# A change to a kernel

A Trainium2 kernel in Tile. Each change is traced through the code before it is run; then its result is given, and at the end why.

## The inputs

From the reference program:

~~~python
D_MODEL = 2048
BATCH = 1
SEQ = 256
DEPTH = 1
CHUNK = 64
D_BRANCH = D_MODEL // 2
HEAD_DIM = 64
RWKV_HEADS = D_BRANCH // HEAD_DIM
ATTN_HEADS = D_BRANCH // HEAD_DIM
LORA_DECAY = 64
LORA_ICLR = 64
DECAY_SCALE = 0.606531
PAST_CHUNKS = 8
PAST = PAST_CHUNKS * CHUNK
BAND = (PAST_CHUNKS + 1) * CHUNK
REL_CLIP = 256
N_BRANCH = 2
NORM_EPS = 1e-6
GN_EPS = 64e-5
IN_SIZES = (D_BRANCH,) * 8 + (D_MODEL,) * 2
D_IN = sum(IN_SIZES)
_first_inputs = first_inputs
_narrow_inputs = first_inputs
N_HEADS = 16
HEAD_DIM_2 = 128
N_KV_HEADS = 4
KV_REP = N_HEADS // N_KV_HEADS
D_ATTN = N_HEADS * HEAD_DIM_2
D_KV = N_KV_HEADS * HEAD_DIM_2
IDX_HEADS = 8
IDX_DIM = 64
TOPK_MAX = 256
Q_BLOCK = 128
SGU_CHUNK = 128
SGU_GROUPS = 16
D_SGU = D_MODEL
SGU_GROUP_DIM = D_SGU // SGU_GROUPS
D_FF = 4 * D_MODEL
REL_BUCKETS = 32
REL_MAX_DIST = 128
EPS = 1e-6
N_BRANCHES = 2
_first_inputs_2 = second_inputs
_narrow_inputs_2 = second_inputs
MIX_WIDTH = D_MODEL
POOL_WIDTH = MIX_WIDTH // 2
def setup_inputs(seed=0):
    out = dict(first_inputs(seed))
    for name, value in second_inputs(seed + 1).items():
        if name != "x":
            out[name + "_2"] = value
    for name, value in third_inputs(seed + 2).items():
        if name != "x":
            out[name + "_3"] = value
    return out
def setup_inputs(seed=0):
    import zlib
    import numpy as np
    out = dict(_drawn_inputs(seed))
    spreads = {}
    factors = {'rel_bias_2': 8.0,
     'norm1_g_2': 8.0,
     'sgu_ln_g_2': 8.0,
     'sgu_ln_b_2': 8.0,
     'sgu_b_2': 8.0,
     'norm2_g_2': 5.285}
    for name, (base, spread) in spreads.items():
        noise = np.random.default_rng([zlib.crc32(name.encode()), seed]).standard_normal(out[name].shape)
        drawn = base * np.exp(spread * noise) if base else spread * noise
        out[name] = __import__('jax').numpy.asarray(drawn.astype(out[name].dtype))
    for name, factor in factors.items():
        out[name] = (out[name] * factor).astype(out[name].dtype)
    return out
~~~

## The kernel

This version passes the check below. Parts that the changes do not touch are left out, as marked.

~~~python
# ... lines 1 to 4 stand in the diff
from concourse import mybir
F32 = mybir.dt.float32
F32R = mybir.dt.float32r
AF = mybir.ActivationFunctionType
ALU = mybir.AluOpType
AX = mybir.AxisListType
S, D = 256, 2048
EPS = 1e-6
NEG = -1e30
_VECS = [
    ("pre_norm_g", 16), ("post_norm_g", 16), ("mu_r", 8), ("mu_k", 8), ("mu_v", 8),
    ("mu_w", 16), ("mu_a", 16), ("w0", 8), ("a0", 8), ("k_k", 8), ("k_a", 8), ("r_k", 8),
    ("ln_x_g", 8), ("ln_x_b", 8), ("b_m0", 16), ("b_m1", 16),
    ("norm1_g_2", 16), ("sgu_ln_g_2", 16), ("sgu_ln_b_2", 16), ("norm2_g_2", 16), ("final_g_2", 16),
    ("norm_mix_g_3", 16), ("pool_scale_3", 8), ("pool_out_norm_g_3", 8),
# ... lines 20 to 43 left out
class Builder:
# ... lines 45 to 55 left out
        self.bgs, self.evq, self.after = [], [], {}
        self.st = {}
    def Q(self, name, shape=None, dt=F32):
        return self.quart.tile([128, 4, 256] if shape is None else shape, dt, name=name, tag="q")
    def X(self, name, shape, dt=F32):
        return self.tmp.tile(shape, dt, name=name, tag="x", bufs=5)
    def T(self, name="t", shape=None, dt=F32):
        return self.tmp.tile([128, 256] if shape is None else shape, dt, name=name, tag="t", bufs=12)
    def SM(self, shape, name="s"):
        return self.tmp.tile(shape, F32, name=name, tag="s", bufs=12)
    def PS(self, name="pbg"):
        return self.pb.tile([128, 512], F32, name=name, tag="bg")
    def newFM(self, name, n):
        return FM([self.Q(name) for _ in range(n // 4)])
    def newHL(self, name, n):
        return HL([self.Q(name, [128, 2, 512], F32R) for _ in range(n // 2)])
    def vec(self, name, i):
        c, _ = VCOL[name]
# ... lines 74 to 77 left out
    def constants(self):
# ... lines 79 to 82 left out
        self.ident = c.tile([128, 128], F32, name="ident")
        nc.gpsimd.memset(self.ident, 0.0)
        nc.gpsimd.affine_select(out=self.ident, in_=self.ident, pattern=[[-1, 128]],
# ... lines 86 to 88 left out
        nc.scalar.copy(c.tile([128, 1], F32, name="warm"), self.ones1)
        self.mhalf = c.tile([128, 32], F32, name="mhalf")
        nc.gpsimd.memset(self.mhalf, -0.5)
    def bg(self, gen):
        self.bgs.append([gen, 0])
# ... lines 94 to 127 left out
    def start(self, gen):
        if gen is not None and not next(gen, True):
            self.evq.append([gen, 0])
    def run(self, panels):
# ... lines 132 to 135 left out
        def load(upto):
            while loaded[0] < min(upto, 2 * n):
# ... lines 138 to 144 left out
                else:
                    src = p.w[p.c0 // p.ncols, (p.k0 + k) // p.half]
                    self.nc.sync.dma_start(t, src.rearrange("p (k c) -> p k c", c=p.ncols))
                self.after.pop(u, lambda: None)()
                loaded[0] += 1
        def cut(i, u):
# ... lines 151 to 153 left out
            hs, ls = split.setdefault(i, ([], []))
# ... lines 155 to 157 left out
            self.nc.scalar.copy(hi, t)
            self.nc.vector.tensor_tensor(lo, t, hi.bitcast(F32), op=ALU.subtract)
            hs.append(hi)
            ls.append(lo)
# ... lines 162 to 164 left out
        ps = {}
        nt = 1
        mm = self.nc.tensor.matmul
        for i, (p, g) in enumerate(groups):
# ... lines 169 to 171 left out
            hs, ls = split.pop(i)
            if g == 0:
                nt = (nt + 1) % 2 if p.mode == "T" else 1
                ps = {}
# ... lines 176 to 184 left out
            for j, tag in units:
                if g == 0:
                    ps[j] = self.pm.tile([128, 512], F32, name="pm", tag=tag)
                out = ps[j]
                for kk in range(p.kg):
                    hi, lo = hs[kk // p.half][:, kk % p.half, :], ls[kk // p.half][:, kk % p.half, :]
# ... lines 191 to 193 left out
                    if p.mode == "F":
                        c = slice(j * 128, (j + 1) * 128)
                        mm(out, hi[:, c], a, start=st, stop=False, skip_group_check=True)
                        mm(out[:, 256:512], lo[:, c], a[:, 0:256], start=False, stop=en, skip_group_check=True)
                    else:
# ... lines 199 to 201 left out
                        mm(o, ah, hi, start=st, stop=False, skip_group_check=True)
                        mm(o, ah, lo, start=False, stop=False, skip_group_check=True)
                        mm(o, al, hi, start=False, stop=en, skip_group_check=True)
# ... lines 205 to 213 left out
    def sum_halves(self, p):
        nc = self.nc
        a = self.T("ev")
        nc.scalar.copy(a, p[:, 256:512])
# ... lines 218 to 221 left out
    def split_act(self, dst, src):
        self.nc.scalar.copy(dst[:, 0:256], src)
        yield
        self.nc.vector.tensor_tensor(dst[:, 256:512], src, dst[:, 0:256].bitcast(F32), op=ALU.subtract)
    def scaled_split(self, dst, src, g):
        self.nc.scalar.activation(dst[:, 0:256], src, AF.Copy, scale=g)
        yield
        self.nc.vector.scalar_tensor_tensor(dst[:, 256:512], src, g, dst[:, 0:256].bitcast(F32),
                                            op0=ALU.mult, op1=ALU.subtract)
    def now(self, gen):
        for _ in gen:
            pass
    def sum_sq(self, accs):
        p = self.PS("pst")
# ... lines 236 to 240 left out
    def rstd(self, sums, n, eps=EPS):
        nc = self.nc
        ms = self.SM([128, 2], "ms")
        nc.vector.tensor_scalar(ms, sums, 1.0 / n, eps, op0=ALU.mult, op1=ALU.add)
        rt = self.const.tile([128, 2], F32, name="rt", tag="rt", bufs=6)
        nc.gpsimd.tensor_tensor(rt, ms, self.mhalf[:, 0:2], op=ALU.pow)
        return rt
    def bcast_psum(self, rt):
        p = self.PS("pbc")
        for t in range(2):
            self.nc.tensor.matmul(p[:, t * 128:(t + 1) * 128], rt[:, t:t + 1].to_broadcast([128, 128]),
                                  self.ident, start=True, stop=True)
        return p[:, 0:256]
    def bcast_tok(self, rt):
        rb = self.const.tile([128, 256], F32, name="rb", tag="rb", bufs=4)
        self.nc.scalar.copy(rb, self.bcast_psum(rt))
# ... lines 257 to 304 stand in the diff
        nc, c = self.nc, self.const
        m = self.mask1 = c.tile([128, 128], F32, name="mask1", tag="c128b")
        nc.gpsimd.memset(m, 1.0)
        for o in (0, 64):
            for cc, op in ((0, ALU.is_gt), (64, ALU.is_ge)):
                v = m[o:o + 64, cc:cc + 64]
                nc.gpsimd.affine_select(out=v, in_=v, pattern=[[1, 64]], compare_op=op, fill=0.0,
                                        base=0, channel_multiplier=-1)
        rm = self.rmask = c.tile([128, 256], F32, name="rmask", tag="c256a")
        nc.gpsimd.memset(rm, 1.0)
        nc.gpsimd.memset(rm[:, 0:256:64], 0.0)
        bo = self.bones = c.tile([128, 128], F32, name="bones", tag="c128a")
        nc.gpsimd.memset(bo, 0.0)
        nc.gpsimd.memset(bo[0:64, 0:64], 1.0)
        nc.gpsimd.memset(bo[64:128, 64:128], 1.0)
# ... lines 320 to 327 left out
    def input_norm(self, x, gname, hl, key):
# ... lines 329 to 334 left out
        acc = self.Q("acc")
        for q, t in enumerate(x.t):
# ... lines 337 to 339 left out
            else:
                sq = self.Q("sq")
# ... lines 342 to 344 left out
    def load_x(self, name, between=False):
        tiles = [self.Q(name) for _ in range(4)]
# ... lines 347 to 354 left out
    def block1(self):
# ... lines 356 to 359 left out
        self.bg(task)
# ... lines 361 to 371 left out
        self.bg(norm())
# ... lines 373 to 386 left out
        def to_tm(key):
            def f(j, p):
                r = self.need("r1")[0]
                if j == 0:
                    st[key] = self.Q(key, [128, 2, 512])
# ... lines 392 to 394 left out
        def bias(hh, s, p):
            g = hh // 4
            if g not in bt:
                t = bt[g] = self.Q("b1", [128, 4, 256])
                nc.sync.dma_start(t, a["bias1"][:, g * 4:(g + 1) * 4, :])
                nc.gpsimd.memset(t[0:64, :, 192:256], NEG)
            yield 2
            t = bt[g][:, hh % 4, :]
            nc.vector.tensor_tensor(s[:, 0:128], p[:, 0:128], t[:, 128:256], op=ALU.add)
            nc.vector.tensor_tensor(s[:, 128:384], p[:, 128:384], t, op=ALU.add)
        def att(hf):
            def rows(x):
                return lambda hh: st[x % hf][(hh // 2) % 4][(hh % 2) * 64:(hh % 2) * 64 + 64, :]
            def v(hh, t):
                return st["vt%d" % hf][:, t, (hh % 8) * 64:(hh % 8) * 64 + 64]
            def out(i, p):
                if i == 4 * hf:
                    st["ao%d" % hf] = self.newFM("ao", 4)
                nc.scalar.copy(st["ao%d" % hf][i % 4], p)
            yield from self.wait_tiles("q%d" % hf, "k%d" % hf)
            yield from self.attention(list(range(hf * 8, hf * 8 + 8)), rows("q%d"), rows("k%d"), v, bias, 64, out)
            st["att%d" % hf] = True
        def qkv(hf):
            c = 512 * hf
            for key, col, ri in (("q%d" % hf, 4096 + c, 2), ("k%d" % hf, 5120 + c, 1)):
                P.append(Panel(W, col, 512, 16, act, to_fm(key, 0, ri), pre=alloc(key, 4)))
            P.append(Panel(W, 6144 + c, 512, 16, act, to_tm("vt%d" % hf), mode="T",
                           post=(lambda hf=hf: self.bg(att(hf)))))
        def lora_load(t, k):
            nc.sync.dma_start(t[:, :, 0:128], a["w1a1"][0, k // 4].rearrange("p (k c) -> p k c", c=128))
            for name, c in (("mu_w", 0), ("mu_a", 64)):
                m = VCOL[name][0] + k
                nc.gpsimd.tensor_tensor(t[:, :, 128 + c:192 + c], t[:, :, c:c + 64],
                                        self.vecs[:, m:m + 4][:, :, None].to_broadcast([128, 4, 64]), op=ALU.mult)
            nc.gpsimd.tensor_tensor(t[:, :, 0:128], t[:, :, 0:128], t[:, :, 128:256], op=ALU.subtract)
        def lora_evac(j, p):
# ... lines 431 to 435 left out
            else:
# ... lines 437 to 440 left out
                w2 = st["w2"] = self.Q("w2", [128, 1024])
# ... lines 442 to 456 left out
        def rkv(hf):
            for n, c in (("r", 0), ("k", 1024), ("v", 2048)):
                key = "p%s%d" % (n, hf)
                P.append(Panel(W, c + 512 * hf, 512, 16, act, mixed(key, n, hf), pre=alloc(key, 4),
                               post=(lambda: self.bg(self.rwkv(hf))) if n == "v" else None))
        qkv(0)
        P.append(Panel(None, 0, 256, 16, act, lora_evac, load=lora_load))
        rkv(0)
        qkv(1)
        for hf in range(2):
            key = "za%d" % hf
            P.append(Panel(W, 7168 + 512 * hf, 512, 16, act, to_fm(key), pre=alloc(key, 4),
                           post=(lambda: self.bg(ya())) if hf else None))
        def ya():
# ... lines 471 to 479 left out
            for i in range(8):
                if i % 2 == 0:
                    st["yah"].t += self.newHL("yah", 2).t
                self.bg(ya_tile(i))
# ... lines 484 to 492 left out
        def ua_evac(q):
            def f(j, p):
# ... lines 495 to 497 left out
                nc.scalar.copy(a_, p[:, 256:512])
# ... lines 499 to 502 left out
        for q in range(4):
            P.append(Panel(a["w_branch_attn"], 512 * q, 512, 8, lambda kt: self.get("yah", kt), ua_evac(q),
                           pre=start_ua if not q else None))
        def ma_evac(q):
            def f(j, p):
# ... lines 508 to 510 left out
                nc.scalar.activation(s, s, AF.Sigmoid, bias=self.vec("b_m1", 4 * q + j))
# ... lines 512 to 515 left out
        for q in range(4):
            P.append(Panel(W, 10240 + 512 * q, 512, 16, act, ma_evac(q)))
        for hf in range(2):
# ... lines 519 to 524 left out
            P.append(Panel(W, 3072 + 512 * hf, 512, 16, act, to_fm(key), pre=alloc(key, 4),
                           post=lambda silu=silu: self.bg(silu())))
        def mr_evac(q):
            def f(j, p):
# ... lines 529 to 535 left out
                nc.scalar.activation(st["mr"][4 * q + j], s, AF.Sigmoid, bias=self.vec("b_m0", 4 * q + j))
# ... lines 537 to 552 left out
        for q in range(4):
            P.append(Panel(W, 8192 + 512 * q, 512, 16, act, mr_evac(q)))
        for q in range(4):
            P.append(Panel(a["w_branch_rwkv"], 512 * q, 512, 8, yr_act, ur_evac(q)))
# ... lines 557 to 560 left out
        def o_evac(q):
            def f(j, p):
# ... lines 563 to 566 left out
                nc.scalar.copy(a_, p[:, 256:512])
# ... lines 568 to 574 left out
        for q in range(4):
            P.append(Panel(a["w_out"], 512 * q, 512, 16, lambda kt: self.get("mg", kt), o_evac(q),
# ... lines 577 to 602 left out
    def rwkv(self, hf):
# ... lines 604 to 609 left out
        for i in range(0, 4, 2):
            pw, pa = self.PS("pw"), self.PS("pa")
            for u in range(2):
                f = slice((f0 + i + u) * 128, (f0 + i + u + 1) * 128)
                o = slice(u * 256, (u + 1) * 256)
                nc.tensor.matmul(pw[:, o], w2[0:64, f], lo[0:64, :], start=True, stop=True)
                nc.tensor.matmul(pa[:, o], w2[64:128, f], lo[64:128, :], start=True, stop=True)
            yield 2
            for u in range(2):
                o = slice(u * 256, (u + 1) * 256)
                nc.scalar.activation(sg[i + u], pw[:, o], AF.Sigmoid, bias=self.vec("w0", f0 + i + u))
                nc.scalar.activation(aa[i + u], pa[:, o], AF.Sigmoid, bias=self.vec("a0", f0 + i + u))
        yield from self.wait_tiles(*("p%s%d" % (n, hf) for n in "rkv"))
        r, k, v = (st["p%s%d" % (n, hf)] for n in "rkv")
        yield 2
        sq = []
        for i in range(4):
            sq.append(self.T("sq"))
            nc.scalar.activation(sq[i], k[i], AF.Square, scale=self.vec("k_k", f0 + i))
            yield
        yield 2
        pss = self.PS("pss")
        pv = pss[:, 0:16].rearrange("p (t h) -> p t h", t=2)
        for i in range(4):
            for t in range(2):
                nc.tensor.matmul(pv[:, t, 2 * i:2 * i + 2], sq[i][:, t * 128:(t + 1) * 128], self.hones,
                                 start=True, stop=True)
# ... lines 637 to 644 stand in the diff
        AR = [self.Q("AR", [128, 2, 4, 128]) for _ in range(2)]
        BK = [self.Q("BK", [128, 2, 4, 128]) for _ in range(2)]
        DC = self.tmp.tile([128, 4, 4], F32, name="DC", tag="DC", bufs=2)
        def operands(i):
            g = f0 + i
            a_, b_ = AR[i // 2][:, i % 2], BK[i // 2][:, i % 2]
            cs = self.T("cs")
            nc.vector.tensor_tensor_scan(cs, self.rmask, sg[i], 0.0, op0=ALU.mult, op1=ALU.add)
            ka = self.T("ka")
# ... lines 654 to 663 stand in the diff
            nc.scalar.activation(E[:, :, 1:65], c4(cs), AF.Exp, scale=-dec)
            nc.scalar.activation(cs, cs, AF.Exp, scale=dec)
            ku = self.T("ku")
            nc.vector.scalar_tensor_tensor(ku, k[i], self.vec("k_k", g), pk[:, 0:256], op0=ALU.mult, op1=ALU.mult)
            nc.vector.tensor_tensor(k[i], ka, k[i], op=ALU.mult)
            yield 2
            nc.gpsimd.tensor_tensor(ka, ku, aa[i], op=ALU.mult)
            nc.gpsimd.tensor_copy(DC[:, i, :], E[:, :, 64])
            nc.vector.scalar_tensor_tensor(a_[:, :, 0:64], c4(ku), -1.0, E[:, :, 0:64], op0=ALU.mult, op1=ALU.mult)
            nc.vector.tensor_tensor(a_[:, :, 64:128], c4(r[i]), E[:, :, 1:65], op=ALU.mult)
            yield
            nc.vector.scalar_tensor_tensor(ku, r[i], self.vec("r_k", g), k[i], op0=ALU.mult, op1=ALU.mult)
            for s, b0, k0 in ((slice(0, 64), 64, 0), (slice(64, 128), 0, 64)):
                nc.gpsimd.tensor_tensor(b_[s, :, b0:b0 + 64], c4(ka)[s], c4(cs)[s], op=ALU.mult)
                nc.gpsimd.tensor_tensor(b_[s, :, k0:k0 + 64], c4(k[i])[s], c4(cs)[s], op=ALU.mult)
            yield 3
            pk = self.PS("pbo")
            nc.tensor.matmul(pk[:, 0:256], self.bones, ku, start=True, stop=True)
            yield 2
            nc.vector.tensor_tensor(r[i], pk[:, 0:256], v[i], op=ALU.mult)
            st[("ops", hf, i)] = True
        for i in range(4):
            self.bg(operands(i))
# ... lines 687 to 690 left out
        ar = lambda i, c: AR[i // 2][:, i % 2, c, :]
        bk = lambda i, c: BK[i // 2][:, i % 2, c, :]
        LT = self.Q("LT", [128, 4, 4, 64])
        mU = self.mask1[:, 0:64][:, None, :].to_broadcast([128, 8, 64])
        for c in (0, 2):
            p = self.PS("pLT")
            for cc in range(2):
                for i in range(4):
                    o = slice((4 * cc + i) * 64, (4 * cc + i + 1) * 64)
                    A, B = ar(i, c + cc), bk(i, c + cc)
# ... lines 701 to 712 left out
        LD, X = self.Q("LD", [64, 1024]), self.Q("X", [64, 1024])
        nc.sync.dma_start(LD, d1)
        nc.gpsimd.memset(X, 0.0)
        nc.gpsimd.memset(X[:, 0:1024:33], 1.0)
        yield 8
        X3 = X.rearrange("p (t j) -> p t j", t=32)
        count = 0
        for s in range(31):
# ... lines 721 to 723 left out
            nc.vector.tensor_tensor(t3, LD[:, s * 32 + s + 1:s * 32 + 32][:, :, None].to_broadcast([64, n, m]),
                                    X3[:, s:s + 1, 0:m].to_broadcast([64, n, m]), op=ALU.mult)
# ... lines 726 to 733 left out
        nc.sync.dma_start(d2, X)
        Zt = self.Q("Zt", [64, 1024])
# ... lines 736 to 738 left out
        Z = self.Q("Z", [128, 4, 4, 64])
        nc.gpsimd.memset(Z, 0.0)
        X1 = self.X("X1", [128, 16, 32])
        Zf = Z.rearrange("p c i t -> p (c i) t")
# ... lines 743 to 750 left out
        T1 = self.X("T1", [128, 16, 32])
        p = self.PS("pT1")
# ... lines 753 to 755 left out
                                 X1[o:o + 32, u, :], start=True, stop=True)
        yield 2
        for o in (32, 96):
            nc.scalar.copy(T1[o:o + 32], p[o:o + 32, :].rearrange("p (u j) -> p u j", u=16))
        yield 3
        p = self.PS("pX21")
        for u in range(16):
            for o in (0, 64):
                nc.tensor.matmul(p[o:o + 32, u * 32:(u + 1) * 32], T1[o + 32:o + 64, u, :],
                                 Zf[o + 32:o + 64, u, 32:64], start=True, stop=True)
        yield 2
        for o in (0, 64):
            nc.vector.tensor_copy(Zf[o:o + 32, :, 32:64], p[o:o + 32, :].rearrange("p (u t) -> p u t", u=16))
        Pt, BT, UV = {}, {}, {}
# ... lines 770 to 831 stand in the diff
                    t = self.T("St", [128, 4, 64])
                    nc.vector.tensor_tensor(t, i4(pS), Sp, op=ALU.add)
# ... lines 834 to 849 stand in the diff
                yield from gram(c + 1)
        while not (all(("gn", hf, c) in st for c in range(4)) and "zs%d" % hf in st):
            yield
        yh = st["yr%d" % hf] = self.newHL("yrh", 4)
        def finish(i):
            t = self.T("yt")
            nc.scalar.activation(t, v[i], AF.Identity, scale=self.vec("ln_x_g", f0 + i), bias=self.vec("ln_x_b", f0 + i))
            yield 2
            nc.gpsimd.tensor_tensor(t, t, bv[i], op=ALU.add)
            nc.gpsimd.tensor_tensor(t, t, st["zr%d" % hf][i], op=ALU.mult)
            yield 2
            yield from self.split_act(yh[i], t)
            yh.ready.add(i)
        for i in range(4):
            self.bg(finish(i))
            yield
    def group_norm(self, y, out, key):
        nc = self.nc
        s = self.SM([128, 4], "gs")
        nc.vector.tensor_reduce(out=s, in_=y, axis=AX.X, op=ALU.add)
        nc.vector.tensor_scalar(s, s, 1.0 / 64, None, op0=ALU.mult)
        yc = self.T("yc", [128, 4, 64])
        nc.vector.tensor_tensor(yc, y, s[:, :, None].to_broadcast([128, 4, 64]), op=ALU.subtract)
        q = self.T("yq", [128, 4, 64])
        nc.scalar.activation(q, yc, AF.Square)
        yield 2
        s2 = self.SM([128, 4], "gs2")
        nc.vector.tensor_reduce(out=s2, in_=q, axis=AX.X, op=ALU.add)
        nc.vector.tensor_scalar(s2, s2, 1.0 / 64, 64e-5, op0=ALU.mult, op1=ALU.add)
        rs = self.SM([128, 4], "grs")
        nc.gpsimd.tensor_tensor(rs, s2, self.mhalf[:, 0:4], op=ALU.pow)
        yield 2
# ... lines 882 to 893 stand in the diff
        def f():
            yield 5
            sq = sums()
            yield 2
            rt = self.rstd(sq, n)
            yield 3
            rb = self.bcast_tok(rt)
            rq = None
            if scale is not None:
                rq = self.const.tile([128, 256], F32, name="rq", tag="rb", bufs=4)
                nc.scalar.mul(rq, rb, scale)
            if square:
                rq = self.const.tile([128, 256], F32, name="rq", tag="rb", bufs=4)
                nc.scalar.activation(rq, rb, AF.Square)
            self.st[key] = (rt, rb, rq)
        self.bg(f())
    def acc_sq(self, accs, x, i, n, scale=None, last=1):
        nc = self.nc
        kw = {} if scale is None else {"scale": scale}
        if i == 0:
            accs.append(self.newacc())
# ... lines 915 to 918 left out
        if i >= n - last:
            accs.append(s)
# ... lines 921 to 925 left out
    def add_to_x(self, x, p):
        nc = self.nc
        a = self.T("ev")
        nc.scalar.copy(a, p[:, 256:512])
# ... lines 930 to 933 left out
    def ff(self, w1, w2, h, rkey, done):
# ... lines 935 to 951 left out
        def down(d, q):
            def f(j, p):
# ... lines 954 to 960 left out
                if d == 3:
                    yield
                    yield from done(4 * q + j)
# ... lines 964 to 967 left out
        for d in range(4):
            for q in range(4):
                P.append(Panel(w1, 2048 * d + 512 * q, 512, 16, lambda kt: self.get(h, kt), up(d, q)))
            for q in range(4):
                P.append(Panel(w2, 512 * q, 512, 16, lambda kt, d=d: hact(d, kt), down(d, q), k0=16 * d))
# ... lines 973 to 981 left out
    def block2(self, start):
# ... lines 983 to 999 left out
        P.append(Panel(W, 3072, 512, 16, act, to_fm("qi"), pre=begin))
        def kw_evac(j, p):
            st["ix"] = self.Q("ix")
# ... lines 1003 to 1005 left out
            self.bg(self.topk())
        P.append(Panel(a["w_ix_2"], 0, 128, 16, act, kw_evac))
        for q in range(4):
            P.append(Panel(W, 512 * q, 512, 16, act, to_fm("q2", 4 * q, 2)))
        P.append(Panel(W, 2048, 512, 16, act, to_fm("k2")))
        def v_evac(j, p):
            if j == 0:
                st["vt2"] = self.Q("vt2", [128, 2, 512])
            nc.scalar.activation(st["vt2"][:, j, :], p, AF.Copy, scale=st["r2"][0][:, j:j + 1])
        bt = {}
        def bias(hh, s, p):
            g = hh // 4
            if g not in bt:
                bt[g] = self.Q("b2", [128, 4, 256])
                nc.sync.dma_start(bt[g], a["bias2"][:, g * 4:(g + 1) * 4, :])
            t = bt[g][:, hh % 4, :]
            nc.gpsimd.tensor_tensor(s[:, 0:128], t[:, 128:256], st["sel0"], op=ALU.add)
            nc.gpsimd.tensor_tensor(s[:, 128:384], t, st["sel1"], op=ALU.add)
            yield 3
            nc.vector.tensor_tensor(s, s, p[:, 0:384], op=ALU.add)
        def att():
            while "sel1" not in st:
                yield
            def out(hh, p):
                nc.scalar.copy(st["q2"][hh], p)
            yield from self.wait_tiles("q2", n=16)
            yield from self.wait_tiles("k2")
            yield from self.attention(list(range(16)), lambda hh: st["q2"][hh], lambda hh: st["k2"][hh // 4],
                                      lambda hh, t: st["vt2"][:, t, (hh // 4) * 128:(hh // 4 + 1) * 128],
                                      bias, 128, out)
            st["att2"] = True
        P.append(Panel(W, 2560, 512, 16, act, v_evac, mode="T", post=lambda: self.bg(att())))
        def vs_evac(q):
            def f(j, p):
# ... lines 1040 to 1042 left out
                if j == 0:
                    st["vs"].append(self.Q("vs", [128, 2, 512]))
                nc.scalar.activation(st["vs"][q][:, j, :], p, AF.Gelu_apprx_tanh, scale=st["r2"][0][:, j:j + 1],
                                     accum_out=st["vsum"][:, j, q:q + 1])
            return f
        for q in range(4):
            P.append(Panel(V, 2048 + 512 * q, 512, 16, act, vs_evac(q), mode="T",
                           post=(lambda: self.bg(self.mixing())) if q == 3 else None))
# ... lines 1051 to 1091 left out
        for q in range(4):
            P.append(Panel(V, 512 * q, 512, 16, act, us_evac(q)))
        for q in range(4):
            P.append(Panel(V, 6144 + 512 * q, 512, 16, act, gb_evac(q)))
        for q in range(4):
            P.append(Panel(V, 4096 + 512 * q, 512, 16, act, ga_evac(q)))
# ... lines 1098 to 1113 left out
        for q in range(4):
            P.append(Panel(a["w_out_2"], 512 * q, 512, 16, lambda kt: self.get("mg2", kt), o_evac(q)))
        return P
    def topk(self):
# ... lines 1118 to 1121 left out
        p = self.PS("pki")
        for o in (0, 64):
            nc.tensor.matmul(p[o:o + 64, 0:256], self.ident[0:64, 0:64], ix[0:64, 0, :], start=True, stop=True)
        pt = self.PS("pwi")
        for t in range(2):
            nc.tensor.transpose(pt[:, t * 128:(t + 1) * 128], ix[:, 0, t * 128:(t + 1) * 128], self.ident)
        yield
        nc.scalar.copy(ix[:, 1, :], p[:, 0:256])
        wt = self.SM([128, 2, 8], "wt")
        nc.scalar.mul(wt, pt[:, 0:256].rearrange("p (t c) -> p t c", t=2)[:, :, 64:72], (8 ** -0.5) * (64 ** -0.5))
        yield
        for t in range(2):
            nk = 128 * (t + 1)
            sc = ix[:, 2 + t, 0:nk]
            cm = self.cmask[:, 256 - nk:256]
            for hp in range(4):
                pp = []
                for u in range(2):
                    p = self.PS("pix")
                    o = slice(u * 64, u * 64 + 64)
                    nc.tensor.matmul(p[:, 0:nk], qi[hp][o, t * 128:(t + 1) * 128], ix[o, 1, 0:nk], start=True, stop=True)
                    pp.append(p)
                yield
                rl = [self.T("rl") for _ in range(2)]
# ... lines 1146 to 1148 left out
                for u in range(2):
                    hh = 2 * hp + u
                    nc.vector.scalar_tensor_tensor(sc, rl[u][:, 0:nk], wt[:, t, hh:hh + 1], sc if hh else cm,
                                                   op0=ALU.mult, op1=ALU.add)
        for t in range(2):
            nk = 128 * (t + 1)
            w = ix[:, 2 + t, 0:nk]
            for i in range(8):
                m8 = self.SM([128, 8], "m8")
# ... lines 1158 to 1169 left out
    def mixing(self):
# ... lines 1171 to 1173 left out
        mu = self.SM([128, 2], "mu")
        nc.vector.tensor_reduce(out=mu, in_=st["vsum"], axis=AX.X, op=ALU.add, negate=True)
        nc.vector.tensor_scalar(mu, mu, 1.0 / D, None, op0=ALU.mult)
        sq = self.SM([128, 2, 4], "vsq")
        for q in range(4):
            for t in range(2):
                s = self.X("vsq", [128, 512])
                nc.scalar.activation(s, vs[q][:, t, :], AF.Square, bias=mu[:, t:t + 1], accum_out=sq[:, t, q:q + 1])
            yield
        var = self.SM([128, 2], "var")
        nc.vector.tensor_reduce(out=var, in_=sq, axis=AX.X, op=ALU.add)
        rt = self.rstd(var, D)
        yield
        for q in range(4):
            ws = self.X("ws", [128, 4, 128])
            nc.sync.dma_start(ws, a["sguT"][:, 4 * q:4 * q + 4, :])
            nc.gpsimd.affine_select(out=ws, in_=ws, pattern=[[0, 4], [1, 128]], compare_op=ALU.is_ge, fill=0.0,
                                    base=0, channel_multiplier=-1)
            bs = self.X("bs", [128, 4, 128])
            src = a["sgu_b"][4 * q:4 * q + 4, :]
            nc.sync.dma_start(bs, bass.AP(tensor=src.tensor, offset=src.offset, ap=[[0, 128], [128, 4], [1, 128]]))
# ... lines 1195 to 1200 left out
            pr = self.PS("prs")
            nc.tensor.matmul(pr, self.ones, ws.rearrange("p g t -> p (g t)"), start=True, stop=True)
            rs = self.X("rsum", [128, 512])
            nc.scalar.copy(rs, pr)
            yield
            for g in range(4):
                fm = 4 * q + g
                p = self.PS("pmx")
                for t in range(2):
                    nc.tensor.matmul(p[:, t * 128:(t + 1) * 128], vs[q][:, t, g * 128:(g + 1) * 128], ws[:, g, :],
                                     start=True, stop=True)
                o = self.T("off")[:, 0:128]
                nc.vector.scalar_tensor_tensor(o, rs[:, g * 128:(g + 1) * 128], self.vec("sgu_ln_b_2", fm), bs[:, g, :],
                                               op0=ALU.mult, op1=ALU.add)
                yield
                nc.vector.scalar_tensor_tensor(mix[g].rearrange("p (c t) -> p c t", c=2),
                                               p[:, 0:256].rearrange("p (c t) -> p c t", c=2),
                                               self.vec("sgu_ln_g_2", fm), o[:, None, :].to_broadcast([128, 2, 128]),
                                               op0=ALU.mult, op1=ALU.add)
                st[("mix", fm)] = True
    def block2_ff(self):
        st, a = self.st, self.aps
        nc = self.nc
        def done(f):
# ... lines 1225 to 1236 left out
            if f == 15:
                self.bg(self.two_norms())
        return self.ff(a["w_ff1_2"], a["w_ff2_2"], "h2", "rf2", done)
    def two_norms(self):
# ... lines 1241 to 1246 left out
        s2 = self.SM([128, 2], "s2")
# ... lines 1248 to 1266 left out
    def block3(self):
# ... lines 1268 to 1280 left out
        def to_tm(key):
            def f(j, p):
                self.need("r3")
                if j == 0:
                    st[key] = self.Q(key, [128, 2, 512])
# ... lines 1286 to 1288 left out
        def bias(hh, s, p):
            g = hh // 4
            if g not in bt:
                bt[g] = self.Q("b3", [128, 4, 256])
                nc.sync.dma_start(bt[g], a["bias3"][:, g * 4:(g + 1) * 4, :])
            yield 2
            t = bt[g][:, hh % 4, :]
            nc.vector.tensor_tensor(s[:, 0:128], p[:, 0:128], t[:, 128:256], op=ALU.add)
            nc.vector.tensor_tensor(s[:, 128:384], p[:, 128:384], t, op=ALU.add)
        def att(hf):
            q, k, v = (st["%s3%d" % (n, hf)] for n in "qkv")
            def out(hh, p):
                if hh == 0:
                    st["ah"], st["acca"] = HL([]), []
                if hh % 2 == 0:
                    st["ah"].t += self.newHL("ah", 2).t
                self.start(finish(hh, p))
            def finish(hh, p):
                o = self.T("ao")
                nc.scalar.copy(o, p)
# ... lines 1309 to 1315 left out
            yield from self.attention(list(range(4 * hf, 4 * hf + 4)), lambda hh: q[hh % 4], lambda hh: k[hh % 4],
                                      lambda hh, t: v[:, t, (hh % 4) * 128:(hh % 4 + 1) * 128], bias, 128, out)
            st["att3%d" % hf] = True
        for hf in range(2):
            P.append(Panel(W, 512 * hf, 512, 16, act, to_fm("u3%d" % hf),
                           post=(lambda hf=hf: self.bg(self.pool(hf)))))
        for hf in range(2):
            c = 512 * hf
            P.append(Panel(W, 1024 + c, 512, 16, act, to_fm("q3%d" % hf, 2)))
            P.append(Panel(W, 2048 + c, 512, 16, act, to_fm("k3%d" % hf)))
            P.append(Panel(W, 3072 + c, 512, 16, act, to_tm("v3%d" % hf), mode="T",
                           post=(lambda hf=hf: self.bg(att(hf)))))
# ... lines 1328 to 1349 left out
        for part, fn in ((0, lambda kt: self.get("ph", kt)), (1, lambda kt: self.get("ah", kt))):
            for q in range(4):
                P.append(Panel(a["w_out_3"], 512 * q, 512, 8, fn, o_evac(part, q), k0=8 * part))
        return P
    def pool(self, hf):
# ... lines 1355 to 1358 left out
        pw = self.Q("pw", [128, 2, 2, 256])
        nc.sync.dma_start(pw, a["pool_w"][2 * hf:2 * hf + 2].rearrange("g (k p) f -> p g k f", p=128))
# ... lines 1361 to 1364 left out
        for gg in range(2):
# ... lines 1366 to 1369 left out
            while n < w:
                t = self.X("win", [128, 2, 256])
# ... lines 1372 to 1375 left out
            f = self.SM([128, 2, 16], "first")
            nc.vector.tensor_tensor(f, s[:, :, 0:16], st["inv"][:, g, :][:, None, :].to_broadcast([128, 2, 16]), op=ALU.mult)
            d = self.X("d", [128, 2, 256])
# ... lines 1379 to 1381 left out
            for ft in range(2):
                p = self.PS("ppl")
                for k in range(2):
                    nc.tensor.matmul(p[:, 0:256], pw[:, gg, k, ft * 128:(ft + 1) * 128], d[:, k, :],
# ... lines 1386 to 1401 left out
    def block3_ff(self):
        nc, st, a = self.nc, self.st, self.aps
        def done(f):
# ... lines 1405 to 1410 left out
        return self.ff(a["w_up_3"], a["w_down_3"], "h4", "r4", done)
# ... lines 1412 to 1414 left out
    def output(self):
# ... lines 1416 to 1421 left out
        for q, x in enumerate(st["x"].t):
            o = self.aps["out"][q].rearrange("p (k t) -> p k t", k=4)
            for k in (slice(0, 2), slice(2, 4)):
                nc.vector.tensor_tensor(x[:, k, :], x[:, k, :], rb[:, None, :].to_broadcast([128, 2, 256]), op=ALU.mult)
                (nc.sync if k.start else nc.scalar).dma_start(o[:, k, :], x[:, k, :])
def program(ctx, tc, aps):
# ... lines 1428 to 1430 left out
    b.run(b.block1() + b.block2(lambda h: b.bg(b.residual(h, "norm1_g_2", "r2"))) + b.block2_ff()
# ... lines 1432 to 1449 left out
def host_layout(i):
    c = np.ascontiguousarray
    o = {"xT": _tiles(i["x"][0].T, 256, 512)[0]}
    src = {
# ... lines 1454 to 1458 left out
    cols = [(src[n] if n in src else i[n][0]).reshape(w, 128).T for n, (_, w) in VCOL.items()]
    o["vecs"] = c(np.concatenate(cols, axis=1))
# ... lines 1461 to 1467 left out
    o["w1a1"] = _tiles(np.concatenate([i["w1"][0], i["a1"][0]], axis=1), 128, 512)
    o["w2a2"] = c(np.concatenate([i["w2"][0], i["a2"][0]], axis=0))
# ... lines 1470 to 1480 left out
def kernel(**inputs):
    import concourse.bacc as bacc
    import concourse.tile as tile
    from concourse.bass_utils import run_bass_kernel_spmd
# ... lines 1485 to 1493 left out
~~~

## The check

Each version is built for the chip and then run in the instruction-level simulator with its race detector on. The run must end, and the outputs must be finite and agree with the reference within bounds. A version can fail by a data race, a semaphore race, a deadlock, NaN or inf, wrong values, a read of memory that it has not written, or a refusal by the build. The simulator fills memory that was never written with NaN and refuses most reads of bytes that still belong to an earlier tile. Tile gives a tile its slot at its first write; tiles of one tag take their slots in the order in which the code first writes them, while other ready work may be reordered; a deadlock over slots is found when the kernel is built.

## Change 1, to the kernel above

~~~diff
--- before.py
+++ after.py
@@ -1,4 +1,5 @@
 import math
+from itertools import zip_longest
 from contextlib import ExitStack
 import numpy as np
 import concourse.bass as bass
@@ -257,48 +258,56 @@
         return rb
     def attention(self, heads, q, k, v, bias, dim, out):
         nc = self.nc
-        pvs, done = {}, []
-        def head(h):
-            p = self.PS("psc")
-            qa, ka = q(h), k(h)
-            nc.tensor.matmul(p[:, 0:128], qa[:, 0:128], ka[:, 0:128], start=True, stop=True)
-            nc.tensor.matmul(p[:, 128:384], qa[:, 128:256], ka, start=True, stop=True)
-            s = self.X("sc", [128, 384])
-            yield from bias(h, s, p)
-            mx = self.SM([128, 2], "mx")
-            nc.vector.tensor_reduce(out=mx[:, 0:1], in_=s[:, 0:128], axis=AX.X, op=ALU.max, negate=True)
-            nc.vector.tensor_reduce(out=mx[:, 1:2], in_=s[:, 128:384], axis=AX.X, op=ALU.max, negate=True)
-            yield 2
-            sm = self.SM([128, 2], "sm")
-            nc.scalar.activation(s[:, 0:128], s[:, 0:128], AF.Exp, bias=mx[:, 0:1], accum_out=sm[:, 0:1])
-            nc.scalar.activation(s[:, 128:384], s[:, 128:384], AF.Exp, bias=mx[:, 1:2], accum_out=sm[:, 1:2])
-            yield 2
-            rs = self.SM([128, 2], "rs")
-            nc.vector.reciprocal(rs, sm)
-            nc.gpsimd.tensor_scalar(s[:, 0:128], s[:, 0:128], rs[:, 0:1], None, op0=ALU.mult)
-            nc.gpsimd.tensor_scalar(s[:, 128:384], s[:, 128:384], rs[:, 1:2], None, op0=ALU.mult)
+        done = []
+        def unit(hs):
+            ps = [self.PS("psc") for _ in hs]
+            for a in (0, 128):
+                for h, p in zip(hs, ps):
+                    qa, ka = q(h), k(h)
+                    nc.tensor.matmul(p[:, a:2 * a + 128], qa[:, a:a + 128], ka[:, 0:a + 128], start=True, stop=True)
+            ss = [self.X("sc", [128, 384]) for _ in hs]
+            for b in zip_longest(*(bias(h, s, p) for h, s, p in zip(hs, ss, ps))):
+                yield max(n or 1 for n in b)
+            mxs = []
+            for s in ss:
+                mx = self.SM([128, 2], "mx")
+                mxs.append(mx)
+                nc.vector.tensor_reduce(out=mx[:, 0:1], in_=s[:, 0:128], axis=AX.X, op=ALU.max, negate=True)
+                nc.vector.tensor_reduce(out=mx[:, 1:2], in_=s[:, 128:384], axis=AX.X, op=ALU.max, negate=True)
+            yield 2
+            sms = []
+            for s, mx in zip(ss, mxs):
+                sm = self.SM([128, 2], "sm")
+                sms.append(sm)
+                nc.scalar.activation(s[:, 0:128], s[:, 0:128], AF.Exp, bias=mx[:, 0:1], accum_out=sm[:, 0:1])
+                nc.scalar.activation(s[:, 128:384], s[:, 128:384], AF.Exp, bias=mx[:, 1:2], accum_out=sm[:, 1:2])
+            yield 2
+            for s, sm in zip(ss, sms):
+                rs = self.SM([128, 2], "rs")
+                nc.vector.reciprocal(rs, sm)
+                nc.gpsimd.tensor_scalar(s[:, 0:128], s[:, 0:128], rs[:, 0:1], None, op0=ALU.mult)
+                nc.gpsimd.tensor_scalar(s[:, 128:384], s[:, 128:384], rs[:, 1:2], None, op0=ALU.mult)
             yield 3
-            p = self.PS("ptr")
-            nc.tensor.transpose(p[:, 0:128], s[:, 0:128], self.ident)
-            nc.tensor.transpose(p[:, 128:256], s[:, 128:256], self.ident)
-            nc.tensor.transpose(p[:, 256:384], s[:, 256:384], self.ident)
-            yield 2
-            nc.scalar.copy(s, p[:, 0:384])
-            yield 2
-            if dim == 128 or h % 2 == 0:
-                pvs[h * dim // 128] = self.PS("ppv")
-            pv = pvs[h * dim // 128]
-            o = pv[(h * dim) % 128:(h * dim) % 128 + dim, 0:256]
-            nc.tensor.matmul(o, v(h, 0), s[:, 0:256], start=True, stop=False, skip_group_check=True)
-            nc.tensor.matmul(o[:, 128:256], v(h, 1), s[:, 256:384], start=False, stop=True,
-                             skip_group_check=True)
-            if dim == 128 or h % 2:
+            for s in ss:
+                p = self.PS("ptr")
+                for c in range(0, 384, 128):
+                    nc.tensor.transpose(p[:, c:c + 128], s[:, c:c + 128], self.ident)
                 yield 2
-                out(h * dim // 128, pv[:, 0:256])
-            done.append(h)
-        for h in heads:
-            self.bg(head(h))
-            yield 3
+                nc.scalar.copy(s, p[:, 0:384])
+            yield 2
+            pv = self.PS("ppv")
+            os = [pv[(h * dim) % 128:(h * dim) % 128 + dim, 0:256] for h in hs]
+            for h, s, o in zip(hs, ss, os):
+                nc.tensor.matmul(o, v(h, 0), s[:, 0:256], start=True, stop=False, skip_group_check=True)
+            for h, s, o in zip(hs, ss, os):
+                nc.tensor.matmul(o[:, 128:256], v(h, 1), s[:, 256:384], start=False, stop=True, skip_group_check=True)
+            yield 2
+            out(hs[0] * dim // 128, pv[:, 0:256])
+            done.extend(hs)
+        n = 128 // dim
+        for i in range(0, len(heads), n):
+            self.bg(unit(heads[i:i + n]))
+            yield 3 * n
         while len(done) < len(heads):
             yield
     def block1_constants(self):
@@ -637,8 +646,11 @@
         yield 2
         mn = self.SM([128, 16], "mn")
         nc.vector.tensor_scalar(mn, pss[:, 0:16], 1e-24, None, op0=ALU.max)
-        rn = self.SM([128, 2, 8], "rn")
-        nc.gpsimd.tensor_tensor(rn.rearrange("p t h -> p (t h)"), mn, self.mhalf[:, 0:16], op=ALU.pow)
+        rn = self.SM([128, 16], "rn")
+        nc.gpsimd.tensor_tensor(rn, mn, self.mhalf[:, 0:16], op=ALU.pow)
+        yield
+        rx = self.Q("rx", [128, 2, 512])
+        nc.gpsimd.tensor_copy(rx.rearrange("p t (h n) -> p (t h) n", n=64), rn[:, :, None].to_broadcast([128, 16, 64]))
         yield 5
         while hf and "sub0" not in st:
             yield
@@ -654,10 +666,9 @@
             nc.scalar.activation(ka, aa[i], AF.Identity, scale=self.vec("k_a", g), bias=self.one_minus[:, 24 + g:25 + g])
             pk = self.PS("pkk")
             for t in range(2):
-                for u in range(2):
-                    nc.tensor.matmul(pk[u * 64:u * 64 + 64, t * 128:(t + 1) * 128],
-                                     rn[:, t, 2 * i + u:2 * i + u + 1].to_broadcast([128, 64]), self.ident,
-                                     start=True, stop=True)
+                nc.tensor.matmul(pk[:, t * 128:(t + 1) * 128],
+                                 rx[:, t, i * 128:(i + 1) * 128], self.ident,
+                                 start=True, stop=True)
             E = self.X("E", [128, 4, 65])
             nc.gpsimd.memset(E[:, :, 0:1], 1.0)
             yield 2
@@ -770,62 +781,82 @@
         def gram(c):
             P_ = Pt[c] = self.Q("P", [128, 2, 4, 128])
             m = self.mask1[:, None, :].to_broadcast([128, 4, 128])
+            ps = [self.PS("pgr") for _ in range(2)]
+            for i in range(4):
+                for par in range(2):
+                    o = slice(par * 64, par * 64 + 64)
+                    nc.tensor.matmul(ps[par][:, i * 128:(i + 1) * 128], bk(i, c)[o, :], ar(i, c)[o, :],
+                                     start=True, stop=True)
+            yield
             for par in range(2):
-                o = slice(par * 64, par * 64 + 64)
-                p = self.PS("pgr")
-                for i in range(4):
-                    nc.tensor.matmul(p[:, i * 128:(i + 1) * 128], bk(i, c)[o, :], ar(i, c)[o, :], start=True, stop=True)
-                yield
-                nc.vector.tensor_tensor(P_[:, par], p.rearrange("p (i t) -> p i t", i=4), m, op=ALU.mult)
+                nc.vector.tensor_tensor(P_[:, par], ps[par].rearrange("p (i t) -> p i t", i=4), m, op=ALU.mult)
             B_ = BT[c] = self.X("BT", [128, 4, 128])
             p = self.PS("pbt")
             for i in range(4):
                 nc.tensor.transpose(p[:, i * 128:(i + 1) * 128], bk(i, c), self.ident)
             yield
             nc.scalar.copy(B_, p.rearrange("p (i t) -> p i t", i=4))
-            U_ = UV[c] = self.X("UV", [128, 4, 2, 64])
-            p = self.PS("pvt")
-            for i in range(4):
-                for o in (0, 64):
-                    nc.tensor.matmul(p[o:o + 64, i * 64:(i + 1) * 64], v[i][o:o + 64, c * 64:(c + 1) * 64],
-                                     self.ident[o:o + 64, o:o + 64], start=True, stop=True)
-            yield
-            for par, o in ((0, 0), (1, 64)):
-                nc.scalar.copy(U_[o:o + 64, :, par, :], p[o:o + 64, 0:256].rearrange("p (i t) -> p i t", i=4))
+            if c % 2 == 0:
+                for u in (c, c + 1):
+                    UV[u] = self.X("UV", [128, 4, 2, 64])
+                p = self.PS("pvt")
+                for i in range(4):
+                    nc.tensor.transpose(p[:, i * 128:(i + 1) * 128], v[i][:, c * 64:(c + 2) * 64], self.ident)
+                yield
+                pv = p.rearrange("p (i h t) -> p i h t", i=4, h=2)
+                for u in range(2):
+                    for par in range(2):
+                        dst, src = UV[c + u][par * 64:par * 64 + 64, :, par, :], pv[u * 64:u * 64 + 64, :, par, :]
+                        if par:
+                            nc.vector.tensor_copy(dst, src)
+                        else:
+                            nc.scalar.copy(dst, src)
         yield from gram(0)
         Sp = None
         i4 = lambda p: p[:, 0:256].rearrange("p (i t) -> p i t", i=4)
         halves = ((0, slice(0, 64), slice(64, 128)), (1, slice(64, 128), slice(0, 64)))
         for c in range(4):
             P_, B_, U_ = Pt.pop(c), BT.pop(c), UV.pop(c)
-            pw = self.PS("pW")
+            pw, py = self.PS("pW"), self.PS("pY")
             for i in range(4):
                 o = slice(i * 64, (i + 1) * 64)
-                for par, f, w in halves:
-                    if c:
+                if c:
+                    for par, f, w in halves:
                         nc.tensor.matmul(pw[w, o], ar(i, c)[f, 0:64], Sp[f, i, :], start=True, stop=False,
                                          skip_group_check=True)
+                for par, f, w in halves:
                     nc.tensor.matmul(pw[w, o], P_[f, par, i, 0:64], U_[f, i, par, :], start=not c, stop=True,
                                      skip_group_check=True)
+            if c:
+                for i in range(4):
+                    for par, f, w in halves:
+                        nc.tensor.matmul(py[f, i * 64:(i + 1) * 64], ar(i, c)[f, 64:128], Sp[f, i, :], start=i == 0,
+                                         stop=False, skip_group_check=True)
             yield
             ws = self.T("ws", [128, 4, 64])
             nc.scalar.copy(ws, i4(pw))
             yield 2
-            pu = self.PS("pU")
+            pu = pw[:, 256:512]
             for i in range(4):
                 for par, f, w in halves:
-                    nc.tensor.matmul(pu[w, i * 64:(i + 1) * 64], Z[w, c, i, :], ws[w, i, :], start=True, stop=True)
+                    nc.tensor.matmul(pu[w, i * 64:(i + 1) * 64], Z[w, c, i, :], ws[w, i, :], start=True, stop=True,
+                                     skip_group_check=True)
             yield
             nc.scalar.copy(U_[64:128, :, 0, :], i4(pu)[64:128])
             nc.vector.tensor_copy(U_[0:64, :, 1, :], i4(pu)[0:64])
             yield 2
             Sn = None
+            pS = py[:, 256:512]
+            for i in range(4 if c < 3 else 0):
+                for par, f, w in halves:
+                    nc.tensor.matmul(pS[f, i * 64:(i + 1) * 64], B_[:, i, f], U_[:, i, par, :], start=not c and i == 0,
+                                     stop=True, skip_group_check=True)
+            for i in range(4):
+                for par, f, w in halves:
+                    nc.tensor.matmul(py[f, i * 64:(i + 1) * 64], P_[:, par, i, 64:128], U_[:, i, par, :], start=False,
+                                     stop=True, skip_group_check=True)
+            yield
             if c < 3:
-                pS = self.PS("pS")
-                for i in range(4):
-                    for par, f, w in halves:
-                        nc.tensor.matmul(pS[f, i * 64:(i + 1) * 64], B_[:, i, f], U_[:, i, par, :], start=True, stop=True)
-                yield
                 Sn = self.T("S", [128, 4, 64])
                 dc = DC[:, :, c][:, :, None].to_broadcast([128, 4, 64])
                 if c:
@@ -834,16 +865,6 @@
                     nc.vector.tensor_tensor(Sn, t, dc, op=ALU.mult)
                 else:
                     nc.vector.tensor_tensor(Sn, i4(pS), dc, op=ALU.mult)
-            py = self.PS("pY")
-            for i in range(4):
-                for par, f, w in halves:
-                    o = py[f, i * 64:(i + 1) * 64]
-                    nc.tensor.matmul(o, P_[:, par, i, 64:128], U_[:, i, par, :], start=True, stop=not c,
-                                     skip_group_check=True)
-                    if c:
-                        nc.tensor.matmul(o, ar(i, c)[f, 64:128], Sp[f, i, :], start=False, stop=True,
-                                         skip_group_check=True)
-            yield
             self.bg(self.group_norm(i4(py), v.t[0][:, :, c * 64:(c + 1) * 64], (hf, c)))
             Sp = Sn
             if c < 3:
@@ -882,12 +903,18 @@
         nc.vector.tensor_tensor(yc, yc, rs[:, :, None].to_broadcast([128, 4, 64]), op=ALU.mult)
         yield 3
         p = self.PS("pyt")
-        for i in range(4):
-            for o in (0, 64):
-                nc.tensor.matmul(p[o:o + 64, i * 64:(i + 1) * 64], yc[o:o + 64, i, :],
-                                 self.ident[o:o + 64, o:o + 64], start=True, stop=True)
+        for j in range(2):
+            nc.tensor.transpose(p[:, j * 128:(j + 1) * 128], yc[:, 2 * j:2 * j + 2, :].rearrange("p i t -> p (i t)"), self.ident)
         yield
-        nc.scalar.copy(out, p[:, 0:256].rearrange("p (i t) -> p i t", i=4))
+        o4 = out.rearrange("p (j e) t -> p j e t", e=2)
+        p4 = p[:, 0:256].rearrange("p (j h t) -> p j h t", j=2, h=2)
+        for e in range(2):
+            for par in range(2):
+                dst, src = o4[par * 64:par * 64 + 64, :, e, :], p4[e * 64:e * 64 + 64, :, par, :]
+                if par:
+                    nc.vector.tensor_copy(dst, src)
+                else:
+                    nc.scalar.copy(dst, src)
         self.st[("gn",) + key] = True
     def rstd_task(self, key, sums, n, scale=None, square=False):
         nc = self.nc
~~~

### Trace

1. The diff in order.
 - Import: adds `zip_longest`.
 - `attention`: one `unit` per 128 output rows. That is two heads for `dim` 64 and one for 128. Tags `bg` (`psc`, `ptr`, `ppv`), `x` (`sc`) and `s`.
 - `rwkv` norm: `rn` becomes [128,16], and `rx` is a new `q` tile [128,2,512].
 - `pkk`: four small matmuls become two from `rx`.
 - `gram`: two `pgr` banks are filled alternately. `pvt` is transposed for two chunks at once, with two `UV` tiles per even `c`.
 - Chunk loop: `pu` moves into `pw[:, 256:512]`, `pS` into `py[:, 256:512]`, with new start flags.
 - `group_norm`: two full transposes and four evacuating copies.

2. Scores. With `a` = 0 the matmul is `p[:, 0:128]`, `qa[:, 0:128]`, `ka[:, 0:128]`. With `a` = 128 it is `p[:, 128:384]`, `qa[:, 128:256]`, `ka[:, 0:256]`. These equal the removed pair. For `dim` 64 the heads sit on rows 0-63 and 64-127, so neighbouring matmuls can run together from different row tiles. Does a bank receive both? Each head has its own `psc` tile [128,512] F32, a whole 2 KiB bank, so no.

3. `zip_longest(*(bias(h, s, p) ...))` calls `bias` eagerly with that trip's values. A bare yield or an exhausted generator gives None, and `n or 1` turns that into 1. In `block1`, head 0 creates `bt[0]` and head 1 finds it, as `g = hh // 4` puts both in one group. `done.extend(hs)` counts 8 heads for 8, so the final loop ends.

4. PV. For heads 0 and 1 the `os` slices are partitions 0-63 and 64-127 of one bank. Head 1's `start=True` comes between head 0's start and its accumulation. Could it clear head 0's bits? The Trainium skill's page on PSUM says a first matmul clears its bank only on the 32-partition quadrants it writes. Head 1 writes quadrants 2 and 3, head 0 uses 0 and 1. Both contract over all 128 rows, so no row-tile clash arises. `out(hs[0] * dim // 128, ...)` gives 0..3, then 4..7 for `hf` 1, as the removed index did.

5. `rx`. `pv` views the sixteen columns as (t h), so `rn[:, 8t+h]`. `"p t (h n) -> p (t h) n"` has strides 512 and 64, with 8·64 = 512, so the merge is regular. GpSimd reads and writes SBUF only. `rx[:, t, i*128:(i+1)*128]` is heads 2i and 2i+1, 64 columns each. The product with `ident` gives `pk[m, t*128+n]` = `rn` of token n and head 2i + m//64. That is what the four matmuls gave. All of `rx` is written before its first read.

6. Does the extra `q` tile exhaust its tag? Its size is 2·512·4 = 4096 bytes, the same as [128,4,256]. It lives from before the `"sub0"` loop until the fourth `operands`. For `hf` 1 its slot is held longer if that loop waits. The pool's count is in left-out lines, so the sum cannot be formed. This remains a risk, without a printed fault.

7. `gram`. The `pgr` matmuls use rows `o` of `bk` and `ar`, one bank per parity. Concurrent row tiles therefore write different banks. Both are filled before the two masks are read out.

8. `pvt`, c = 0. The transpose of `v[i][:, 0:128]` gives p[token, i·128 + par·64 + n]. The copy moves `pv[u*64:..., :, par, :]` to `UV[u][par*64:..., :, par, :]`, the old layout `U_[o + token, i, par, n]`. For u = 1, par = 0 partitions 64-127 go to 0-63. Is that shift legal? The Trainium skill's VectorE page judges input and output start quadrants separately, and these copies have one input each. ACT and DVE read the same bank and quadrants. Tile serializes two engines on one bank of one tensor.

9. `group_norm` overwrites `v.t[0]` in chunk `c`. Could the wider transpose read an overwritten chunk? `gram(0)` reads chunks 0 and 1 before any step. `gram(2)` runs after step 1 and reads 128:256, while only columns 0:128 have been handed to `group_norm`. It closes.

10. `UV` lifetimes. c = 1 finds `UV[1]` from `gram(0)`, and c = 3 finds `UV[3]` from `gram(2)`. In `x`, five slots: BT0, UV0, UV1, then BT1 after step 0's last uses. `UV[1]` waits on BT1, but the two `sc` of an attention unit need no later `x` tile. After step 1, `gram(2)` takes three slots when BT1 and UV1 have had their last use. Likely no cycle follows inside these lines.

11. `pw`. For c > 0 and each `i`, the Sp matmul starts quadrants `w`, the other parity starts the other half, then both P_ matmuls add. A start for the next `i` clears bits only of finished columns. `pu` starts in columns 256:512 after `ws` has been copied, because it reads `ws`. It clears bits but not data, and nothing adds to W later. Row tile `f` always goes to half `w`, so two row tiles never share a quadrant at once.

12. `py`, c = 0. pS starts at i = 0 for each half and clears the entire bank on that half. Trips i = 1..3 have clear bits and overwrite. The P_ matmuls into 0:256 have `start=False`, find clear bits and overwrite, correct since Sp is absent. c = 1: Sp at i = 0 starts each half, i = 1..3 overwrite, pS finds 256:512 clear and overwrites, then P_ adds on set bits. c = 3: pS is skipped, and Sp has already started. Could pS and P_ swap at c = 0? They share a bank of one tensor and TensorE keeps their queue order under Tile's bank-level dependencies. MATMULs complete in program order.

13. `bg` slots. `pw` holds until `U_` is filled, `py` until `group_norm` has read it; step c = 0 first writes `py` after the `pw` reads can finish. A unit's two `psc` need two `sc`, each freed through an earlier unit's `ptr`, whose first write precedes a third unit's `psc` (step 9 against 12). The number of `bg` slots is left out.

14. `group_norm`. `p[(e,n), j·128 + par·64 + t]` holds `yc[par·64+t, 2j+e, n]`. The copy puts it at partition par·64+n, i = 2j+e, column t, which is the old result. All four (e, par) cases together cover `out`.

15. The printed lines give equal values and ordered accesses. The riskiest new access is `py` and `pS` sharing a bank with one start per half; the i = 0 clear covering the whole bank closes it. The residue is slot pressure from `rx` and the paired tiles, a deadlock that would show at build. A pass is the forecast.

Verdict before the run: it passes the check (chance of passing: 77 in 100).

### Result

The version passed the check. It also gave the right result on a Trainium2 chip.

## Why change 1 passed

A near version read memory that it had not written, or went out of bounds:

~~~text
RuntimeError: Attempt to read data for sbuf tensor sc_823 (id: 143) accessed memory that's uninitialized
~~~

From that version to this one:

~~~diff
--- before.py
+++ after.py
@@ -1,3 +1,4 @@
 import math
+from itertools import zip_longest
 from contextlib import ExitStack
 import numpy as np
@@ -266,5 +267,5 @@
                     nc.tensor.matmul(p[:, a:2 * a + 128], qa[:, a:a + 128], ka[:, 0:a + 128], start=True, stop=True)
             ss = [self.X("sc", [128, 384]) for _ in hs]
-            for b in zip(*(bias(h, s, p) for h, s, p in zip(hs, ss, ps))):
+            for b in zip_longest(*(bias(h, s, p) for h, s, p in zip(hs, ss, ps))):
                 yield max(n or 1 for n in b)
             mxs = []
~~~

In `block1`, `dim` is 64, so `unit` runs two `bias` generators. Each does `yield 2` and only then writes its score tile with two `tensor_tensor` adds, `s[:, 0:128]` and `s[:, 128:384]`. Both must therefore be resumed after their only yield.

With `zip`, the first round takes 2 from each. The second round resumes head 0, which issues its adds and ends. `zip` stops there and never resumes head 1. The second `sc` tile stays unwritten, and the first `tensor_reduce` over `s[:, 0:128]` reads it. The message fits: `sc_823` is "uninitialized". It does not name the head or the reading instruction; the second head of a pair, read in that `tensor_reduce`, is likely.

`zip_longest` fills the ended generator's place with None and resumes the other, so head 1's adds are issued before the loop ends; `n or 1` keeps `max` valid. With `dim` 128 there is one generator, which either form runs to its end.

The deciding rule is Python's, read from the code; the message confirms it. The old `head` used `yield from bias(h, s, p)`, which always finished its generator. The result records a correct chip run for this version; no chip run of the near version is shown.

The trace in hindsight. The forecast was right. Step 3 came closest, with "an exhausted generator gives None", but never showed that head 1's adds are then issued; step 15 put the greatest risk at `py` and `pS`.

Step 11, "Row tile `f` always goes to half `w`": false for `pu`, where `Z[w, c, i, :]` and `ws[w, i, :]` go to half `w`. Reading `ws` still orders it after W.

Step 8 answers for the shift at u = 1, par = 0 from the VectorE page, but `par` 0 takes `nc.scalar.copy(dst, src)`, which that page does not cover; the shift there rests on the result, not on the reason given.

Step 13, "each freed through an earlier unit's `ptr`": the last reads of `sc` are the `ppv` matmuls. By the yields those come at 15, after the third unit's `psc` at 12.

Steps 6 and 13 rested on left-out slot counts, and 13 also on the left-out generator driver. The pass settles the slot doubts for this build.

To carry over. When generators are merged into one lockstep loop, check what each does after its last yield: `zip` stops at the first one that ends and leaves the later ones unresumed, so their final writes are never issued.
